# A change to a kernel

A Trainium2 kernel in Tile. Each change is traced through the code before it is run; then its result is given, and at the end why.

## The inputs

From the reference program:

~~~python
D_MODEL = 1024
BATCH = 1
SEQ = 2048
DEPTH = 1
MIX_WIDTH = D_MODEL
CONV_WIDTH = MIX_WIDTH // 2
SGU_WIDTH = MIX_WIDTH - CONV_WIDTH
HEAD_DIM = 64
CONV_HEADS = CONV_WIDTH // HEAD_DIM
SGU_HEADS = SGU_WIDTH // HEAD_DIM
CONV_K = 3
CHUNK = 128
IN_COLS = 3 * CONV_WIDTH + 2 * SGU_WIDTH
D_FF = ((8 * D_MODEL // 3 + 255) // 256) * 256
N_MOD = 6
EPS = 1e-6
kernel_name = "hybrid_shortconv_chunked_sgu_adaln"
_first_inputs = setup_inputs
_narrow_inputs = setup_inputs
_drawn_inputs = setup_inputs
def setup_inputs(seed: int = 0) -> dict:
    key = jax.random.key(seed)
    ks = jax.random.split(key, 20)
    f32 = jnp.float32
    nrm = lambda k, shape, scale: jax.random.normal(k, shape, f32) * scale
    gain = lambda k, shape: 1.0 + 0.02 * jax.random.normal(k, shape, f32)
    return {
        "x": nrm(ks[0], (BATCH, SEQ, D_MODEL), 1.0),
        "c": nrm(ks[1], (BATCH, D_MODEL), 1.0),
        "w_mod": nrm(ks[2], (DEPTH, D_MODEL, N_MOD * D_MODEL), D_MODEL ** -0.5),
        "b_mod": nrm(ks[3], (DEPTH, N_MOD * D_MODEL), 0.01),
        "norm_mix": gain(ks[4], (DEPTH, D_MODEL)),
        "w_in": nrm(ks[5], (DEPTH, D_MODEL, IN_COLS), D_MODEL ** -0.5),
        "conv_w": nrm(ks[6], (DEPTH, CONV_K, CONV_WIDTH), CONV_K ** -0.5),
        "v_norm": gain(ks[7], (DEPTH, SGU_WIDTH)),
        "w_s": nrm(ks[8], (DEPTH, SGU_HEADS, CHUNK, CHUNK), CHUNK ** -0.5),
        "b_s": gain(ks[9], (DEPTH, SGU_HEADS, CHUNK)),
        "out_norm_a": gain(ks[10], (DEPTH, CONV_WIDTH)),
        "out_norm_b": gain(ks[11], (DEPTH, SGU_WIDTH)),
        "w_out": nrm(ks[12], (DEPTH, MIX_WIDTH, D_MODEL), MIX_WIDTH ** -0.5),
        "norm_ffn": gain(ks[13], (DEPTH, D_MODEL)),
        "w_up": nrm(ks[14], (DEPTH, D_MODEL, 2 * D_FF), D_MODEL ** -0.5),
        "w_down": nrm(ks[15], (DEPTH, D_FF, D_MODEL), D_FF ** -0.5),
        "norm_final": gain(ks[16], (D_MODEL,)),
    }
def setup_inputs(seed=0):
    import zlib
    import numpy as np
    out = dict(_first_inputs(seed))
    spreads = {}
    factors = {'b_mod': 3.433,
     'norm_mix': 3.884,
     'v_norm': 8.0,
     'b_s': 8.0,
     'out_norm_a': 7.032,
     'out_norm_b': 7.067,
     'norm_ffn': 4.388,
     'norm_final': 2.906}
    for name, (base, spread) in spreads.items():
        noise = np.random.default_rng([zlib.crc32(name.encode()), seed]).standard_normal(out[name].shape)
        drawn = base * np.exp(spread * noise) if base else spread * noise
        out[name] = __import__('jax').numpy.asarray(drawn.astype(out[name].dtype))
    for name, factor in factors.items():
        out[name] = (out[name] * factor).astype(out[name].dtype)
    return out
def setup_inputs(seed=0):
    out = dict(_narrow_inputs(seed))
    wider = {'v_norm': 6.12, 'b_s': 4.27, 'out_norm_a': 3.33, 'out_norm_b': 3.36, 'norm_final': 3.24}
    for name, times in wider.items():
        mean = out[name].mean()
        out[name] = (mean + times * (out[name] - mean)).astype(out[name].dtype)
    return out
def setup_inputs(seed=0):
    import zlib
    import numpy as np
    out = dict(_drawn_inputs(seed))
    spreads = {}
    factors = {}
    for name, (base, spread) in spreads.items():
        noise = np.random.default_rng([zlib.crc32(name.encode()), seed]).standard_normal(out[name].shape)
        drawn = base * np.exp(spread * noise) if base else spread * noise
        out[name] = __import__('jax').numpy.asarray(drawn.astype(out[name].dtype))
    for name, factor in factors.items():
        out[name] = (out[name] * factor).astype(out[name].dtype)
    return out
~~~

## The kernel

This version passes the check below.

~~~python
from contextlib import ExitStack, nullcontext
import concourse.bass as bass
import concourse.tile as tile
from concourse import mybir
from concourse.masks import make_identity
from concourse._compat import with_exitstack
F32 = mybir.dt.float32
F32R = mybir.dt.float32r
AF = mybir.ActivationFunctionType
ALU = mybir.AluOpType
P = 128
S = 2048
D = 1024
CW = 512
FF = 2816
HD = 64
NH = 8
Q = 512
NQ = S // Q
NB = 2
QB = NQ // NB
KT = D // P
CT = CW // P
NJ = FF // P
NPR = NJ // 2
EPS = 1e-6
HS = 0.375 ** 0.2
V_NMIX, V_NFFN, V_NFIN, V_ONA, V_ONB, V_CW, V_BMOD, V_BS = 0, 8, 16, 24, 28, 32, 44, 92
NVEC = 100
U_CONV, U_V, U_U, U_OUT, U_FF = 0, 12, 16, 20, 28
NU = U_FF + 3 * NJ
LEFT = {"P1": "A11", "P2": "A12", "P3": "S4", "P4": "A22", "P5": "S1", "P6": "S2", "P7": "S3"}
RIGHT = {"P1": "B11", "P2": "B21", "P3": "B22", "P4": "T4", "P5": "T1", "P6": "T2", "P7": "T3"}
RIGHTS = tuple(RIGHT.values())
@with_exitstack
def trunk_kernel(
    ctx: ExitStack,
    tc: tile.TileContext,
    xT: bass.AP,
    crow: bass.AP,
    wpair: bass.AP,
    wmodT: bass.AP,
    vecs: bass.AP,
    vnorm: bass.AP,
    wsT: bass.AP,
    wts: bass.AP,
    outT: bass.AP,
):
    nc = tc.nc
    const = ctx.enter_context(tc.tile_pool(name="const", bufs=1))
    pool = ctx.enter_context(tc.tile_pool(name="pool", bufs=1))
    psum = ctx.enter_context(tc.tile_pool(name="psum", bufs=8, space=bass.MemoryType.PSUM))
    gd = [{n: tc.dram_tile([P, NB, Q], F32, name=f"gd_{p}_{n}") for n in RIGHTS} for p in range(NPR)]
    sd = [tc.dram_tile([P, 4, 512], F32, name=f"sd_{p}") for p in range(NPR)]
    hd = [{n: tc.dram_tile([P, 4, Q], F32, name=f"hd_{b}_{n}") for n in RIGHTS} for b in range(NB)]
    xd = [[tc.dram_tile([P, 4, Q], F32, name=f"xd_{b}_{k}") for k in range(4)] for b in range(NB)]
    rd = [[tc.dram_tile([P, Q], F32, name=f"rd_{b}_{i}") for i in range(QB)] for b in range(NB)]
    def ps_tile(name):
        return psum.tile([P, Q], F32, tag="ps", name=name)
    def panel(name, shape, dt=F32R):
        return pool.tile(shape, dt, tag="panel", name=name, bufs=14)
    def xslot(name, shape, dt=F32):
        return pool.tile(shape, dt, tag="x", name=name, bufs=4)
    def wslot(name):
        return pool.tile([P, 2, 512], F32R, tag="w", name=name, bufs=6)
    def rawslot(name):
        return pool.tile([P, 1024], F32, tag="raw", name=name, bufs=4)
    def tmx(name):
        return pool.tile([P, Q + 2], F32, tag="t", name=name, bufs=17)
    def tmp(name):
        return tmx(name)[:, :Q]
    vec = const.tile([P, NVEC], F32, name="vec")
    ident = const.tile([P, P], F32, name="ident")
    ones_r = {n: const.tile([P, P], F32R, name=f"ones_{n}") for n in (D, CW)}
    for n, ones in ones_r.items():
        nc.vector.memset(ident, 1.0 / n)
        nc.vector.tensor_copy(ones, ident)
    ones_d = ones_r[D].bitcast(F32)
    eps_t = const.tile([P, 1], F32, name="eps_t")
    nc.vector.memset(eps_t, EPS * HS ** -2)
    make_identity(nc, ident)
    mod = const.tile([P, 48], F32, name="mod")
    gain = const.tile([P, 2, KT], F32, name="gain")
    halo = const.tile([P, CT, 2], F32, name="halo")
    nc.vector.memset(halo, 0.0)
    vn_b = const.tile([P, CW], F32, name="vn_b")
    def vcol(i):
        return vec[:, i:i + 1]
    def gcol(dt):
        return mod[:, 40 + dt:41 + dt]
    def rsqrt_into(r, ms, n):
        nc.scalar.activation(r, ms, AF.Abs_reciprocal_sqrt, bias=eps_t, scale=HS ** -2)
        y = tmp("y")[:, :n]
        a = tmp("a")[:, :n]
        nc.vector.tensor_mul(y, r, r)
        nc.vector.scalar_tensor_tensor(out=y, in0=ms, scalar=EPS, in1=y, op0=ALU.add, op1=ALU.mult)
        nc.vector.scalar_tensor_tensor(
            out=a, in0=y, scalar=-10.0 / 3.0 * HS ** 2, in1=y, op0=ALU.add, op1=ALU.mult
        )
        nc.vector.scalar_tensor_tensor(out=r, in0=a, scalar=5.0 * HS ** 4, in1=r, op0=ALU.add, op1=ALU.mult)
    def square_into(acc, src, first, add=None):
        if first:
            square = nc.scalar.activation(acc, src, AF.Square)
        else:
            sq = tmp("sq")[:, :src.shape[-1]]
            square = nc.scalar.activation(sq, src, AF.Square)
            (add or nc.vector).tensor_add(acc, acc, sq)
        return square.ins
    def rms_finish(ms, n, name):
        r = tmp(f"R_{name}")[:, :n]
        rsqrt_into(r, ms, n)
        return r
    def rms_sum(sums, name, add=None):
        total = sums[0]
        for t in sums[1:]:
            (add or nc.gpsimd).tensor_add(total, total, t)
        hi, lo = [pool.tile([P, Q + 2], F32R, tag="t", name=f"{k}_{name}", bufs=17)[:, :Q] for k in ("hi", "lo")]
        nc.scalar.copy(hi, total)
        nc.vector.tensor_sub(lo, total, hi.bitcast(F32))
        return hi, lo
    def rms_rows(halves, n, name):
        ms = ps_tile(f"ms_{name}")
        for k, h in enumerate(halves):
            nc.tensor.matmul(ms, ones_r[n], h, start=k == 0, stop=k == 1)
        return rms_finish(ms, Q, name)
    def split(dst, src, sub=None):
        nc.scalar.copy(dst[:, 0, :], src)
        (sub or nc.vector).tensor_sub(dst[:, 1, :], src, dst[:, 0, :].bitcast(F32))
    last = {}
    def load_raw(u, name):
        raw = rawslot(f"raw_{name}")
        last["load"] = nc.sync.dma_start(raw, wts[u]).ins
        return raw
    def halves(u, name, slot=None):
        raw = load_raw(u, name)
        out = []
        for k in range(2):
            w = (slot or wslot)(f"w_{name}_{k}")
            split(w, raw[:, k * 512:k * 512 + 512])
            out.append(w)
        return out
    def mm3(ps, l_hi, l_lo, r_hi, r_lo, start, stop, onto=False):
        nc.tensor.matmul(ps, l_hi, r_hi, start=start, stop=False, skip_group_check=onto)
        nc.tensor.matmul(ps, l_hi, r_lo, start=False, stop=False, skip_group_check=onto)
        nc.tensor.matmul(ps, l_lo, r_hi, start=False, stop=stop, skip_group_check=onto)
    def project(ps, ws, hq, kts=range(KT)):
        for kt in kts:
            w = ws[kt // 4]
            ksl = slice(kt % 4 * P, kt % 4 * P + P)
            mm3(ps, w[:, 0, ksl], w[:, 1, ksl], hq[kt][:, 0, :], hq[kt][:, 1, :], kt == 0, kt == KT - 1)
    cw = xslot("cw", [P, 2, D])
    cb = cw[:, 0, :]
    def add_bias(t):
        nc.vector.tensor_add(mod[:, t:t + 1], mod[:, t:t + 1], vcol(V_BMOD + t))
    def modulation(t, w):
        nc.vector.scalar_tensor_tensor(
            out=w, in0=w, scalar=1.0, in1=cb, op0=ALU.mult, op1=ALU.mult, accum_out=mod[:, t:t + 1]
        )
        add_bias(t)
    def gains(i, g0, kt):
        nc.vector.scalar_tensor_tensor(
            out=gain[:, i, kt:kt + 1], in0=mod[:, 24 * i + 8 + kt:24 * i + 9 + kt], scalar=1.0,
            in1=vcol(g0 + kt), op0=ALU.add, op1=ALU.mult,
        )
    todo = list(range(16, 48))
    def more_modulation(n):
        for _ in range(min(n, len(todo))):
            t = todo.pop(0)
            raw = rawslot(f"wm_{t}")
            nc.sync.dma_start(raw, wmodT[t - 16])
            modulation(t, raw)
            if 32 <= t < 40:
                gains(1, V_NFFN, t - 32)
    def scaled(dst, src, r, i, kt):
        nc.vector.scalar_tensor_tensor(
            out=dst, in0=src, scalar=gain[:, i, kt:kt + 1], in1=r, op0=ALU.mult, op1=ALU.mult
        )
    def shifted(h, u, i, kt):
        sh = mod[:, 24 * i + kt:24 * i + kt + 1]
        nc.scalar.activation(h[:, 0, :], u, AF.Identity, bias=sh)
        nc.vector.scalar_tensor_tensor(
            out=h[:, 1, :], in0=u, scalar=sh, in1=h[:, 0, :].bitcast(F32), op0=ALU.add, op1=ALU.subtract
        )
    def load_x(q):
        xs = []
        for kt in range(KT):
            xt = tmx(f"xin_{q}_{kt}")[:, :Q]
            nc.sync.dma_start(xt, xT[q, :, kt, :])
            xs.append(xt)
        return xs
    def x_squares(q, xs, add=None):
        acc = tmp(f"acc_sx_{q}")
        for kt in range(KT):
            square_into(acc, xs[kt], kt == 0, add)
        return acc
    def hi_lo_views(name, n):
        out = []
        for k in range(n // 2):
            t = panel(f"{name}_{k}", [P, 2, 2, Q])
            out += [t[:, 0], t[:, 1]]
        return out
    class Inputs:
        def __init__(self, q):
            self.q, self.h, self.t = q, [], None
        def add(self, src, r, kt, busy=False):
            if kt % 2 == 0:
                self.t = panel(f"h_{self.q}_{kt}", [P, 2, 2, Q])
            h = self.t[:, kt % 2]
            if busy:
                nc.gpsimd.tensor_mul(src, src, r)
                nc.scalar.activation(src, src, AF.Identity, bias=mod[:, kt:kt + 1], scale=gain[:, 0, kt:kt + 1])
                split(h, src)
            else:
                u = tmp(f"u_{self.q}_{kt}")
                scaled(u, src, r, 0, kt)
                shifted(h, u, 0, kt)
            self.h.append(h)
            return h
    class Conv:
        def __init__(self, b):
            self.b = b
            self.ya = None
            self.begun = set()
        def gate(self, ct, i, cg, hc, bg):
            b = self.b
            if self.ya is None:
                self.ya = [xslot(f"ya_{b}_{k}", [P, 4, Q]) for k in range(QB)]
                self.acc = [tmp(f"acc_sa_{b}_{k}") for k in range(QB)]
            cgs = tmp(f"cg_{b}_{ct}_{i}")
            nc.scalar.copy(cgs, cg)
            z = tmx(f"z_{b}_{ct}_{i}")
            nc.vector.tensor_copy(z[:, 0:2], halo[:, ct, :])
            nc.vector.tensor_mul(z[:, 2:], hc, cgs)
            nc.vector.tensor_copy(halo[:, ct, :], z[:, Q:Q + 2])
            t = tmp(f"cv_{b}_{ct}_{i}")
            nc.scalar.mul(t, z[:, 0:Q], vcol(V_CW + ct))
            for k in (1, 2):
                nc.vector.scalar_tensor_tensor(
                    out=t, in0=z[:, k:k + Q], scalar=vcol(V_CW + 4 * k + ct), in1=t,
                    op0=ALU.mult, op1=ALU.add,
                )
            y = self.ya[i][:, ct, :]
            nc.vector.tensor_mul(y, bg, t)
            square_into(self.acc[i], y, i not in self.begun)
            self.begun.add(i)
        def total(self):
            self.sums = [rms_sum([acc], f"a{self.b}_{i}") for i, acc in enumerate(self.acc)]
        def normalise(self, i):
            r = rms_rows(self.sums[i], CW, f"a{self.b}_{i}")
            for ct in range(CT):
                nc.vector.tensor_mul(self.ya[i][:, ct, :], self.ya[i][:, ct, :], r)
        def split(self, i):
            views = hi_lo_views(f"ya_{self.b}_{i}", CT)
            for ct in range(CT):
                scaled_split(views[ct], self.ya[i][:, ct, :], vcol(V_ONA + ct))
            return views
    def scaled_split(h, src, col):
        nc.scalar.mul(h[:, 0, :], src, col)
        nc.vector.scalar_tensor_tensor(
            out=h[:, 1, :], in0=src, scalar=col, in1=h[:, 0, :].bitcast(F32), op0=ALU.mult, op1=ALU.subtract
        )
    def token_rms(t, name):
        n = Q // P
        ms = pool.tile([P, n], F32, tag="ms", name=f"ms_{name}", bufs=1)
        for c in range(n):
            sq = tmp(f"sq_{name}")
            nc.scalar.activation(sq, t[:, c, :], AF.Square, accum_out=ms[:, c:c + 1])
        nc.vector.tensor_scalar_mul(ms, ms, 1.0 / CW)
        r = pool.tile([P, n], F32, tag="rt", name=f"rt_{name}", bufs=2)
        rsqrt_into(r, ms, n)
        return r
    def token_major(u0, hqs, outs, name, after=lambda kt: None):
        pss = [[ps_tile(f"{name}_{i}_{c}") for c in range(Q // P)] for i in range(len(hqs))]
        for kt in range(KT):
            if kt % 2 == 0:
                ws = halves(u0 + kt // 2, f"{name}_{kt // 2}")
            w = ws[kt % 2]
            for i, hq in enumerate(hqs):
                for c in range(Q // P):
                    csl = slice(c * P, c * P + P)
                    mm3(pss[i][c], hq[kt][:, 0, csl], hq[kt][:, 1, csl], w[:, 0, :], w[:, 1, :],
                        kt == 0, kt == KT - 1)
            after(kt)
        for i, out in enumerate(outs):
            for c in range(Q // P):
                nc.scalar.activation(out[:, c, :], pss[i][c], AF.Gelu_apprx_tanh)
    def spatial_gate(u, vn, ws_sb, name):
        for hp in range(NH // 2):
            ps = ps_tile(f"mx_{name}_{hp}").rearrange("p (h c d) -> p h c d", h=2, d=HD)
            for k in range(2):
                h = 2 * hp + k
                dsl = slice(h * HD, h * HD + HD)
                nc.tensor.matmul(ps[:, k], ws_sb[:, h * P:h * P + P], vn[:, :, dsl], start=True, stop=True)
            for k in range(2):
                h = 2 * hp + k
                dsl = slice(h * HD, h * HD + HD)
                nc.vector.scalar_tensor_tensor(
                    out=u[:, :, dsl], in0=ps[:, k], scalar=vcol(V_BS + h), in1=u[:, :, dsl],
                    op0=ALU.add, op1=ALU.mult,
                )
        r = token_rms(u, f"y_{name}")
        for c in range(Q // P):
            nc.vector.tensor_scalar_mul(u[:, c, :], u[:, c, :], r[:, c:c + 1])
    def channel_major(y, name):
        out = hi_lo_views(f"yb_{name}", CT)
        for ct in range(CT):
            ps = ps_tile(f"tr_{name}_{ct}")
            for c in range(Q // P):
                csl = slice(c * P, c * P + P)
                nc.tensor.transpose(ps[:, csl], y[:, c, ct * P:ct * P + P], ident)
            scaled_split(out[ct], ps, vcol(V_ONB + ct))
        return out
    def spatial_weights(dst):
        nc.sync.dma_start(dst.rearrange("p (h i) -> p h i", h=NH), wsT)
        nc.gpsimd.affine_select(
            out=dst.rearrange("p (h i) -> p h i", h=NH), in_=dst.rearrange("p (h i) -> p h i", h=NH),
            compare_op=ALU.is_ge, fill=0.0, base=0, pattern=[[0, NH], [1, P]], channel_multiplier=-1,
        )
    def mixer(b, hT, conv, ws_sb, step):
        vn = [panel(f"v_{b}_{i}", [P, 4, Q], F32) for i in range(QB)]
        conv.total()
        token_major(U_V, hT, vn, f"v{b}", lambda kt: (more_modulation(2), step()))
        for i in range(QB):
            conv.normalise(i)
        for i, v in enumerate(vn):
            r = token_rms(v, f"v{b}_{i}")
            for c in range(Q // P):
                nc.vector.scalar_tensor_tensor(
                    out=v[:, c, :], in0=v[:, c, :], scalar=r[:, c:c + 1], in1=vn_b, op0=ALU.mult, op1=ALU.mult
                )
        us = [panel(f"u_{b}_{i}", [P, 4, Q], F32) for i in range(QB)]
        y = []
        token_major(U_U, hT[:1], us[:1], f"u{b}_0", lambda kt: (more_modulation(1), step()))
        spatial_gate(us[0], vn[0], ws_sb, f"{b}_0")
        y.append(conv.split(0))
        def after(kt):
            step()
            if kt == 5:
                y[0] += channel_major(us[0], f"{b}_0")
        token_major(U_U, hT[1:], us[1:], f"u{b}_1", after)
        spatial_gate(us[1], vn[1], ws_sb, f"{b}_1")
        y.append(conv.split(1))
        return y, lambda: channel_major(us[1], f"{b}_1")
    def out_proj(b, y, late, step):
        xt = [xslot(f"x1_{b}_{k}", [P, 2, 2, Q]) for k in range(4)]
        for k in range(4):
            for d in range(2):
                nc.sync.dma_start(xt[k][:, d], xT[QB * b:QB * b + QB, :, 2 * k + d, :].rearrange("q p c -> p q c"))
        x1 = [xt[dt // 2][:, dt % 2] for dt in range(KT)]
        for i in range(QB):
            acc = tmp(f"s1_{b}_{i}")
            for dt in range(KT):
                ws = halves(U_OUT + dt, f"o{b}_{i}_{dt}")
                ps = ps_tile(f"o{b}_{i}_{dt}")
                project(ps, ws, y[i])
                x = x1[dt][:, i]
                nc.vector.scalar_tensor_tensor(
                    out=x, in0=ps, scalar=mod[:, 16 + dt:17 + dt], in1=x, op0=ALU.mult, op1=ALU.add
                )
                nc.sync.dma_start(xd[b][dt // 2][:, 2 * (dt % 2) + i, :], x)
                if dt < KT - 1:
                    square_into(acc, x, dt == 0)
                else:
                    sq = tmp("sq")
                    nc.scalar.activation(sq, x, AF.Square)
                if (i, dt) == (0, 1):
                    y[1] += late()
                step()
            late_rms.append((b, i, rms_sum([acc, sq], f"1{b}_{i}")))
    late_rms = []
    def finish_rms():
        for b, i, sums in late_rms:
            r = rms_rows(sums, D, f"1{b}_{i}")
            nc.sync.dma_start(rd[b][i], r)
        late_rms.clear()
    class Late:
        def __init__(self):
            self.stores = []
        def put(self, dst, t):
            self.stores.append((dst, t))
        def flush(self):
            with tc.issue_after(last["load"]):
                for dst, t in self.stores:
                    nc.sync.dma_start(dst, t)
            self.stores = []
    def ffn_inputs(b):
        late = Late()
        def put(name, kt, t):
            late.put(hd[b][name][:, kt, :], t)
        def get(i, kt):
            t = tmp(f"b_{b}_{i}_{kt}")
            nc.sync.dma_start(t, xd[b][kt // 2][:, 2 * (kt % 2) + i, :])
            return t
        def scale(i, t):
            nc.gpsimd.tensor_mul(t, t, rs[i])
        def shift(kt, t):
            nc.scalar.activation(
                t, t, AF.Identity, bias=mod[:, 24 + kt:25 + kt], scale=gain[:, 1, kt:kt + 1]
            )
        rs = [tmp(f"r_{b}_{i}") for i in range(QB)]
        for i in range(QB):
            nc.sync.dma_start(rs[i], rd[b][i])
        yield
        for kt in range(4):
            late.flush()
            b11, t1 = get(0, kt), get(1, kt)
            yield
            scale(0, b11)
            scale(1, t1)
            yield
            shift(kt, b11)
            shift(kt, t1)
            put("B11", kt, b11)
            t2 = get(1, kt + 4)
            yield
            late.flush()
            nc.gpsimd.tensor_sub(t1, t1, b11)
            put("T1", kt, t1)
            scale(1, t2)
            yield
            late.flush()
            shift(kt + 4, t2)
            put("B22", kt, t2)
            b21 = get(0, kt + 4)
            yield
            late.flush()
            scale(0, b21)
            yield
            shift(kt + 4, b21)
            put("B21", kt, b21)
            nc.gpsimd.tensor_sub(t2, t2, t1)
            put("T2", kt, t2)
            yield
            late.flush()
            nc.gpsimd.tensor_sub(b11, t2, b11)
            put("T3", kt, b11)
            yield
            late.flush()
            nc.gpsimd.tensor_sub(b21, b21, t2)
            put("T4", kt, b21)
            yield
        late.flush()
    def down_sums():
        late = Late()
        def get(p, name):
            t = tmp(f"{name}_d{p}")
            u = U_FF + 3 * (2 * p + int(name[2]) - 1) + 2
            nc.sync.dma_start(t, wts[u][:, 512 * (int(name[1]) - 1):][:, :512])
            return t
        def put(p, name, t):
            late.put(sd[p][:, ("S2", "S1", "S4", "S3").index(name), :], t)
        for p in range(NPR):
            a21, a22, a11 = [get(p, n) for n in ("A21", "A22", "A11")]
            nc.gpsimd.tensor_add(a21, a21, a22)
            put(p, "S1", a21)
            nc.gpsimd.tensor_sub(a11, a21, a11)
            put(p, "S2", a11)
            yield
            late.flush()
            nc.gpsimd.tensor_sub(a22, a22, a11)
            put(p, "S3", a22)
            a12 = get(p, "A12")
            nc.gpsimd.tensor_sub(a12, a12, a11)
            put(p, "S4", a12)
            yield
            late.flush()
    ORDER_UP = ("P1", "P5", "P6", "P2", "P7", "P3", "P4")
    BACKGROUND_0, BACKGROUND_1 = (1, 2, 4, 5), (2, 5)
    ORDER_DOWN = ("P1", "P6", "P7", "P4", "P5", "P3", "P2")
    class Panel:
        def __init__(self, b):
            self.b, self.t = b, {}
        def load(self, name):
            self.raw = []
            for kt in range(4):
                raw = tmp(f"raw_{name}_{self.b}_{kt}")
                nc.sync.dma_start(raw, hd[self.b][name][:, kt, :])
                self.raw.append(raw)
        def split(self, name):
            self.t[name] = hi_lo_views(f"{name}_{self.b}", 4)
            for kt in range(4):
                split(self.t[name][kt], self.raw[kt])
        def steps(self):
            for p in ORDER_UP:
                self.load(RIGHT[p])
                yield
                self.split(RIGHT[p])
                yield
    class Up:
        def __init__(self, b, j, t):
            self.b, self.j, self.t = b, j, t
            self.w, self.ps = {}, {}
            self.rg, self.ru = [load_raw(U_FF + 3 * j + k, f"gu{b}_{j}_{k}") for k in range(2)]
            self.sx = {}
        def put(self, name, src):
            if name[0] == "A":
                self.w[name] = wslot(f"{name}_{self.b}_{self.j}")
            else:
                k = "S1S2S3S4".index(name) // 4
                if k not in self.sx:
                    self.sx[k] = xslot(f"ws_{self.b}_{self.j}_{k}", [P, 2, 2, 512], F32R)
                self.w[name] = self.sx[k][:, int(name[1]) % 2]
            split(self.w[name], src)
        def weights(self, p):
            a11, a12, a21, a22 = self.rg[:, :512], self.rg[:, 512:], self.ru[:, :512], self.ru[:, 512:]
            if p == "P1":
                self.put("A11", a11)
                nc.gpsimd.tensor_add(a21, a21, a22)
                nc.gpsimd.tensor_sub(a11, a21, a11)
            elif p == "P5":
                self.put("S1", a21)
                nc.gpsimd.tensor_sub(a21, a22, a11)
            elif p == "P6":
                self.put("S2", a11)
            elif p == "P2":
                self.put("A12", a12)
                nc.gpsimd.tensor_sub(a12, a12, a11)
            elif p == "P7":
                self.put("S3", a21)
            elif p == "P3":
                self.put("S4", a12)
            else:
                self.put("A22", a22)
        def product(self, p):
            n = f"{self.b}_{self.j}"
            bank = {"P5": "d", "P3": "d", "P2": "e"}.get(p, "a")
            first = p in ("P1", "P5", "P2")
            if first:
                self.ps[bank] = ps_tile(f"gu{n}_{bank}")
            ps = self.ps[bank]
            w, t = self.w[LEFT[p]], self.t[RIGHT[p]]
            for kt in range(4):
                ksl = slice(kt * P, kt * P + P)
                mm3(ps, w[:, 0, ksl], w[:, 1, ksl], t[kt][:, 0, :], t[kt][:, 1, :],
                    first and kt == 0, kt == 3, not first)
            return getattr(self, "after_" + p)()
        def copy(self, name, bank):
            t = tmp(f"{name}_{self.b}_{self.j}")
            return t, nc.scalar.copy(t, self.ps[bank]).ins
        def after_P1(self):
            self.s, ins = self.copy("s", "a")
            return ins
        def after_P5(self):
            self.c22, ins = self.copy("c22", "d")
            return ins
        def after_P6(self):
            self.u, ins = self.copy("u", "a")
            return ins
        def after_P2(self):
            nc.vector.tensor_add(self.s, self.ps["e"], self.s)
            return nc.scalar.activation(self.s, self.s, AF.Silu).ins
        def after_P7(self):
            return nc.vector.tensor_add(self.c22, self.ps["a"], self.c22).ins
        def after_P3(self):
            nc.vector.tensor_add(self.u, self.ps["d"], self.u)
            nc.scalar.activation(self.u, self.u, AF.Silu)
            return nc.vector.tensor_mul(self.c22, self.c22, self.u).ins
        def after_P4(self):
            return nc.vector.tensor_mul(self.s, self.ps["a"], self.s).ins
    class Pair:
        def __init__(self, b, p, t):
            self.b, self.p = b, p
            self.us = [Up(b, 2 * p + k, t) for k in range(2)]
        def weights(self, prod):
            for u in self.us:
                u.weights(prod)
        def product(self, prod):
            for u in self.us:
                ins = u.product(prod)
            return ins
        def put(self, name, g):
            nc.sync.dma_start(gd[self.p][name][:, self.b, :], g)
        def sums(self):
            (b11, t1), (b21, b22) = [(u.s, u.c22) for u in self.us]
            nc.gpsimd.tensor_sub(t1, t1, b11)
            self.t2 = tmp(f"t2_{self.b}_{self.p}")
            nc.gpsimd.tensor_sub(self.t2, b22, t1)
        def stores(self):
            (b11, t1), (b21, b22) = [(u.s, u.c22) for u in self.us]
            for name, g in (("B11", b11), ("B21", b21), ("B22", b22), ("T1", t1), ("T2", self.t2)):
                self.put(name, g)
            nc.gpsimd.tensor_sub(b11, self.t2, b11)
            nc.gpsimd.tensor_sub(b21, b21, self.t2)
        def last_stores(self):
            self.put("T3", self.us[0].s)
            self.put("T4", self.us[1].s)
    def ups(panels, begin, backgrounds):
        todo = [(b, p) for b in range(NB) for p in range(NPR)]
        pair, before = begin, None
        for n, (b, p) in enumerate(todo):
            after = Pair(*todo[n + 1], panels[todo[n + 1][0]].t) if n + 1 < len(todo) else None
            bg = backgrounds[b]
            due = pair.due
            for k, prod in enumerate(ORDER_UP):
                ins = pair.product(prod)
                with tc.issue_after(ins):
                    if k == 0 and due:
                        pair.weights(due)
                    if k and after:
                        after.weights(ORDER_UP[k - 1])
                if p == NPR - 1 and b + 1 < NB:
                    if k:
                        panels[b + 1].split(RIGHT[ORDER_UP[k - 1]])
                    panels[b + 1].load(RIGHT[prod])
                elif p == 0 and b and k == 0:
                    panels[b].split(RIGHT[ORDER_UP[-1]])
                if before:
                    if k == 0:
                        before.sums()
                    if k == 3:
                        with tc.issue_after(last["load"]):
                            before.stores()
                    if k == 5:
                        with tc.issue_after(last["load"]):
                            before.last_stores()
                if k in (BACKGROUND_0, BACKGROUND_1)[b]:
                    next(bg, None)
            if after:
                after.due = ORDER_UP[-1]
            if p == NPR - 1:
                for _ in bg:
                    pass
            before, pair = pair, after
        return before
    def down(last_pair):
        x, ps = [[] for _ in range(NB)], {}
        fs = [Finish(b, x[b]) for b in range(NB)]
        def left(prod, p):
            w = wslot(f"{LEFT[prod]}_d{p}")
            name = LEFT[prod]
            if name[0] == "A":
                src = wts[U_FF + 3 * (2 * p + int(name[2]) - 1) + 2][:, 512 * (int(name[1]) - 1):][:, :512]
            else:
                src = sd[p][:, ("S2", "S1", "S4", "S3").index(name), :]
            raw = tmp(f"raw_{name}_d{p}")
            last["load"] = nc.sync.dma_start(raw, src).ins
            split(w, raw)
            return w
        def right(prod, p):
            t = panel(f"{RIGHT[prod]}_d{p}", [P, 2, NB * Q])
            raw = rawslot(f"raw_{RIGHT[prod]}_d{p}")
            nc.sync.dma_start(raw, gd[p][RIGHT[prod]].rearrange("p b q -> p (b q)"))
            split(t, raw)
            return [t[:, :, b * Q:b * Q + Q] for b in range(NB)]
        def products(prod, p, b, w, t, first, ss=range(4)):
            for s in ss:
                ssl = slice(s * P, s * P + P)
                mm3(ps[b, s], w[:, 0, ssl], w[:, 1, ssl], t[:, 0, :], t[:, 1, :],
                    first and p == 0, p == NPR - 1, not first)
        def update(b, s, hi, i):
            dt = s + 4 * hi
            nc.vector.scalar_tensor_tensor(
                out=x[b][dt][:, i], in0=ps[b, s], scalar=gcol(dt), in1=x[b][dt][:, i], op0=ALU.mult, op1=ALU.add
            )
        lands = {"P1": (0, 0), "P6": (0, 1), "P7": (1, 1), "P4": (1, 0), "P5": (1, 1), "P3": (0, 1)}
        early = {("P1", p): (left("P1", p), right("P1", p)) for p in range(3)}
        last_pair.sums()
        last_pair.stores()
        last_pair.last_stores()
        for prod in ORDER_DOWN[:-1]:
            first = prod in ("P1", "P5")
            if first:
                for b in range(NB):
                    for s in range(4):
                        ps[b, s] = ps_tile(f"d_{prod}_{b}_{s}")
            for p in range(NPR):
                w, t = early.pop((prod, p), None) or (left(prod, p), right(prod, p))
                for b in range(NB):
                    products(prod, p, b, w, t[b], first)
                if prod == "P1" and 2 <= p < 10:
                    b, k = (p - 2) % 2, (p - 2) // 2
                    xt = (panel if b else xslot)(f"x2_{b}_{k}", [P, 2, 2, Q], F32)
                    with tc.issue_after(last["load"]):
                        nc.sync.dma_start(xt.rearrange("p a q c -> p (a q) c"), xd[b][k])
                    x[b] += [xt[:, 0], xt[:, 1]]
                if p in (3, 7) and prod in ("P5", "P3"):
                    fs[p // 4].squares(int(prod == "P3"), range(4, KT))
            for b in range(NB):
                for s in range(4):
                    update(b, s, *lands[prod])
        lag = 6
        rights, lefts = {}, {}
        for n in range(NPR + lag):
            while len(rights) < min(n + 3, NPR):
                rights[len(rights)] = right("P2", len(rights))
            for b in range(NB):
                p = n - b * lag
                for k in range(5 if n == NPR + 1 else 3):
                    if 0 <= p + k < NPR and (b, p + k) not in lefts:
                        lefts[b, p + k] = left("P2", p + k)
                if p == 0:
                    for s in range(4):
                        ps[b, s] = ps_tile(f"d_P2_{b}_{s}")
                if 0 <= p < NPR - 3 * b:
                    products("P2", p, b, lefts[b, p], rights[p][b], True)
            if n == 0:
                for f in fs:
                    f.squares(1, range(4))
                    f.add_up(1)
            if n in (2, 4):
                fs[n // 2 - 1].normalise(1)
            if n == NPR - 1:
                for s in range(4):
                    update(0, s, 0, 0)
                    fs[0].square(0, s)
                fs[0].add_up(0, nc.vector)
            if n == NPR + 1:
                fs[0].normalise(0, spare=True)
        for s in range(4):
            for p in range(NPR - 3, NPR):
                products("P2", p, 1, lefts[1, p], rights[p][1], True, [s])
            update(1, s, 0, 0)
            fs[1].square(0, s)
            if s < 3:
                nc.vector.tensor_add(fs[1].sums[0][0], fs[1].sums[0][0], fs[1].sums[0][s + 1])
        ms = ps_tile("ms_last")
        nc.tensor.matmul(ms, ones_d, fs[1].sums[0][0], start=True, stop=False)
        nc.tensor.matmul(ms, ones_d, fs[1].sums[0][4], start=False, stop=True)
        fs[1].normalise(0, rms_finish(ms, Q, "last"))
    class Finish:
        def __init__(self, b, x):
            self.b, self.x, self.sums, self.total = b, x, {}, {}
        def add_up(self, i, add=None):
            self.total[i] = rms_sum(self.sums[i], f"f{self.b}_{i}", add)
        def square(self, i, dt):
            sq = tmp("sq")
            nc.scalar.activation(sq, self.x[dt][:, i], AF.Square)
            self.sums.setdefault(i, []).append(sq)
        def squares(self, i, dts=range(KT)):
            acc = tmp(f"sf_{self.b}_{i}")
            for dt in dts:
                square_into(acc, self.x[dt][:, i], dt == dts[0], nc.gpsimd)
            self.sums.setdefault(i, []).append(acc)
        def normalise(self, i, r=None, spare=False):
            if r is None:
                r = rms_rows(self.total[i], D, f"f{self.b}_{i}")
            for dt in range(KT):
                xi = self.x[dt][:, i]
                if spare:
                    nc.scalar.mul(xi, xi, vcol(V_NFIN + dt))
                    nc.gpsimd.tensor_mul(xi, xi, r)
                else:
                    nc.vector.scalar_tensor_tensor(
                        out=xi, in0=xi, scalar=vcol(V_NFIN + dt), in1=r, op0=ALU.mult, op1=ALU.mult
                    )
                nc.sync.dma_start(outT[QB * self.b + i, :, dt, :], xi)
    def start():
        n = 8
        nc.scalar.activation(mod[:, 0:1], eps_t, AF.Silu)
        c_sb = rawslot("c_sb")[:1, :]
        nc.sync.dma_start(c_sb, crow)
        xs = load_x(0)
        nc.sync.dma_start(vec, vecs)
        cps = [ps_tile(f"c_{k}") for k in range(2)]
        for k in range(2):
            nc.tensor.matmul(cps[k], ones_d[:1, :], c_sb[:, k * Q:k * Q + Q], start=True, stop=True)
        ms = ps_tile("ms_x0")
        conv = Conv(0)
        pss = [ps_tile(f"c0_{u}_0") for u in range(n)]
        acc = tmp("sx_0")
        for kt in range(KT):
            square = square_into(acc, xs[kt], kt == 0)
            if kt in (3, 5):
                k = (kt - 3) // 2
                with tc.issue_after(square):
                    nc.scalar.activation(cb[:, k * Q:k * Q + Q], cps[k], AF.Silu, scale=float(D))
        nc.tensor.matmul(ms, ones_d, acc, start=True, stop=True)
        h0 = Inputs(0)
        for kt in range(KT):
            pair = xslot(f"wp_{kt}", [P, 2, D])
            nc.sync.dma_start(pair, wpair[kt])
            raw = rawslot(f"raw_c0_k{kt}")
            nc.sync.dma_start(
                raw.rearrange("p (u c) -> p u c", u=n),
                wts[U_CONV:U_CONV + n, :, kt * P:kt * P + P].rearrange("u p c -> p u c"),
            )
            if kt == 0:
                nc.gpsimd.tensor_mul(pair[:, 0, :], pair[:, 0, :], cb)
                nc.scalar.activation(pair[:, 0, :], pair[:, 0, :], AF.Copy, accum_out=mod[:, 0:1])
            else:
                with tc.issue_after(head) if kt == 1 else nullcontext():
                    modulation(kt, pair[:, 0, :])
            with tc.issue_after(head) if kt == 1 else nullcontext():
                modulation(8 + kt, pair[:, 1, :])
            gains(0, V_NMIX, kt)
            w = panel(f"c0_k{kt}", [P, 2, 1024])
            split(w, raw, nc.gpsimd)
            if kt == 0:
                r = rms_finish(ms, Q, "x0")
                with tc.issue_after(nc.cur_bb.bb.instructions[-1]):
                    add_bias(0)
            h = h0.add(xs[kt], r, kt)
            head = nc.cur_bb.bb.instructions[-1]
            for u in range(n):
                sl = slice(u * P, u * P + P)
                mm3(pss[u], w[:, 0, sl], w[:, 1, sl], h[:, 0, :], h[:, 1, :], kt == 0, kt == KT - 1)
        xs = []
        for k in range(2):
            half = panel(f"x_1_{k}", [P, 4, Q], F32)
            nc.sync.dma_start(half, xT[1, :, 4 * k:4 * k + 4, :])
            xs += [half[:, t, :] for t in range(4)]
        total = rms_sum([x_squares(1, xs)], "x1")
        row = {(u, 0): ps for u, ps in enumerate(pss)}
        def unit(u, i, h, ws=None):
            ws = ws or halves(U_CONV + u, f"c0_{u}_{i}")
            row[u, i] = ps_tile(f"c0_{u}_{i}")
            project(row[u, i], ws, h)
        def gate(ct, i):
            conv.gate(ct, i, *[row[3 * ct + k, i] for k in range(3)])
        gate(0, 0)
        gate(1, 0)
        unit(8, 0, h0.h)
        r = rms_rows(total, D, "x1")
        h1 = Inputs(1)
        for kt in range(KT):
            h1.add(xs[kt], r, kt)
        gate(2, 0)
        spatial_weights(cw[:, 1, :])
        nc.sync.dma_start(vn_b, vnorm.partition_broadcast(P))
        for u in (9, 10, 11):
            unit(u, 0, h0.h)
        gate(3, 0)
        for u in (9, 10, 11, 8, 6, 7, 0, 1, 2, 3, 4, 5):
            unit(u, 1, h1.h)
            more_modulation(1)
            if u in (11, 7, 2, 5):
                gate(u // 3, 1)
        return [h0.h, h1.h], conv, cw[:, 1, :]
    def prepare(b, hT):
        for i in range(QB):
            q = QB * b + i
            with tc.issue_after(last["load"]):
                xs = load_x(q)
            yield
            h = Inputs(q)
            hT.append(h.h)
            acc = tmp(f"sx_{q}")
            for kt in range(KT):
                square_into(acc, xs[kt], kt == 0, nc.gpsimd)
                yield
            total = rms_sum([acc], f"x{q}")
            for _ in range(4):
                yield
            r = rms_rows(total, D, f"x{q}")
            for kt in range(KT):
                h.add(xs[kt], r, kt, True)
                yield
    def restart(b, hT, step):
        conv = Conv(b)
        ws_sb = xslot(f"ws_{b}", [P, D])
        spatial_weights(ws_sb)
        for ct in range(CT):
            ws = [halves(U_CONV + 3 * ct + k, f"c{b}_{ct}_{k}") for k in range(3)]
            for i in range(QB):
                row = []
                for k in range(3):
                    ps = ps_tile(f"c{b}_{3 * ct + k}_{i}")
                    project(ps, ws[k], hT[i])
                    row.append(ps)
                conv.gate(ct, i, *row)
                step()
            if ct == 0:
                finish_rms()
        return hT, conv, ws_sb
    def stepper(g, n=1):
        return lambda: [next(g, None) for _ in range(n)]
    hT, conv, ws_sb = start()
    h0, hT = hT, []
    def later():
        for _ in range(14):
            yield
        yield from prepare(1, hT)
    g = later()
    y, late = mixer(0, h0, conv, ws_sb, stepper(g))
    out_proj(0, y, late, stepper(g, 2))
    for _ in g:
        pass
    g = ffn_inputs(0)
    step = stepper(g)
    restart_step = lambda: None if late_rms else step()
    hT, conv, ws_sb = restart(1, hT, restart_step)
    y, late = mixer(1, hT, conv, ws_sb, stepper(g, 2))
    for _ in g:
        pass
    panels = [Panel(b) for b in range(NB)]
    def begin():
        yield from panels[0].steps()
    g = begin()
    out_proj(1, y, late, stepper(g))
    for _ in g:
        pass
    first = Pair(0, 0, panels[0].t)
    for prod in ORDER_UP:
        first.weights(prod)
    first.due = None
    def inputs():
        finish_rms()
        yield from ffn_inputs(1)
    down(ups(panels, first, [inputs(), down_sums()]))
def _columns(a):
    return a.reshape(-1, P).T
def _k_tiles(w):
    return w.reshape(-1, P, w.shape[1]).transpose(1, 0, 2)
def _layouts(x, c, w_mod, b_mod, norm_mix, w_in, conv_w, v_norm, w_s, b_s,
             out_norm_a, out_norm_b, w_out, norm_ffn, w_up, w_down, norm_final):
    import numpy as np
    units = []
    for ct in range(CT):
        for k in (1, 2, 0):
            o = k * CW + ct * P
            units.append(_k_tiles(w_in[0][:, o:o + P]))
    for o in (2048, 1536):
        for k in range(4):
            units.append(_k_tiles(w_in[0][2 * k * P:(2 * k + 2) * P, o:o + CW]))
    for dt in range(KT):
        units.append(_k_tiles(w_out[0][:, dt * P:dt * P + P]))
    for j in range(NJ):
        units.append(_k_tiles(w_up[0][:, j * P:j * P + P]))
        units.append(_k_tiles(w_up[0][:, FF + j * P:FF + j * P + P]))
        units.append(w_down[0][j * P:j * P + P])
    pairs = w_mod[0].T.reshape(6, KT, P, D)[:2].transpose(1, 2, 0, 3)
    vecs = np.concatenate(
        [_columns(norm_mix[0]), _columns(norm_ffn[0]), _columns(norm_final), _columns(out_norm_a[0]),
         _columns(out_norm_b[0]), _columns(conv_w[0].reshape(-1)), _columns(b_mod[0]), b_s[0].T], axis=1)
    return {
        "xT": x[0].T.reshape(KT, P, NQ, Q).transpose(2, 1, 0, 3),
        "crow": c[0],
        "wpair": pairs,
        "wmodT": w_mod[0].T.reshape(48, P, D)[16:],
        "vecs": vecs,
        "vnorm": v_norm[0],
        "wsT": w_s[0].transpose(2, 0, 1),
        "wts": np.stack([u.reshape(P, 1024) for u in units]),
    }
def kernel(**inputs):
    import numpy as np
    import concourse.bacc as bacc
    from concourse.bass_utils import run_bass_kernel_spmd
    nc = bacc.Bacc("TRN2", target_bir_lowering=False, num_devices=1, dynamic_dma_scratch_size=1024)
    arrays, args = {}, []
    for name, a in _layouts(**{k: np.asarray(v) for k, v in inputs.items()}).items():
        a = np.ascontiguousarray(a)
        arrays[f"in_{name}"] = a
        args.append(nc.dram_tensor(f"in_{name}", a.shape, mybir.dt.from_np(a.dtype), kind="ExternalInput").ap())
    out = nc.dram_tensor("outT", (NQ, P, KT, Q), F32, kind="ExternalOutput").ap()
    with tile.TileContext(nc) as tc:
        trunk_kernel(tc, *args, out)
    r = run_bass_kernel_spmd(nc, [arrays], core_ids=[0])
    got = r.results[0]["outT"]
    return np.ascontiguousarray(got.transpose(0, 3, 2, 1)).reshape(1, S, D)
~~~

## The check

Each version is built for the chip and then run in the instruction-level simulator with its race detector on. The run must end, and the outputs must be finite and agree with the reference within bounds. A version can fail by a data race, a semaphore race, a deadlock, NaN or inf, wrong values, a read of memory that it has not written, or a refusal by the build. The simulator fills memory that was never written with NaN and refuses most reads of bytes that still belong to an earlier tile. Tile gives a tile its slot at its first write; tiles of one tag take their slots in the order in which the code first writes them, while other ready work may be reordered; a deadlock over slots is found when the kernel is built.

## Change 1, to the kernel above

~~~diff
--- before.py
+++ after.py
@@ -693,12 +693,12 @@
                         ps[b, s] = ps_tile(f"d_P2_{b}_{s}")
                 if 0 <= p < NPR - 3 * b:
                     products("P2", p, b, lefts[b, p], rights[p][b], True)
-            if n == 0:
-                for f in fs:
-                    f.squares(1, range(4))
-                    f.add_up(1)
             if n in (2, 4):
-                fs[n // 2 - 1].normalise(1)
+                fs[n // 2 - 1].squares(1, range(4))
+            if n in (3, 5):
+                fs[n // 2 - 1].add_up(1)
+            if n in (6, 8):
+                fs[n // 2 - 3].normalise(1)
             if n == NPR - 1:
                 for s in range(4):
                     update(0, s, 0, 0)
@@ -711,11 +711,11 @@
                 products("P2", p, 1, lefts[1, p], rights[p][1], True, [s])
             update(1, s, 0, 0)
             fs[1].square(0, s)
-            if s < 3:
-                nc.vector.tensor_add(fs[1].sums[0][0], fs[1].sums[0][0], fs[1].sums[0][s + 1])
+            if s in (1, 2):
+                nc.vector.tensor_add(fs[1].sums[0][0], fs[1].sums[0][0], fs[1].sums[0][s])
         ms = ps_tile("ms_last")
-        nc.tensor.matmul(ms, ones_d, fs[1].sums[0][0], start=True, stop=False)
-        nc.tensor.matmul(ms, ones_d, fs[1].sums[0][4], start=False, stop=True)
+        for k in (0, 3, 4):
+            nc.tensor.matmul(ms, ones_d, fs[1].sums[0][k], start=k == 0, stop=k == 4)
         fs[1].normalise(0, rms_finish(ms, Q, "last"))
     class Finish:
         def __init__(self, b, x):
@@ -778,9 +778,9 @@
                 nc.gpsimd.tensor_mul(pair[:, 0, :], pair[:, 0, :], cb)
                 nc.scalar.activation(pair[:, 0, :], pair[:, 0, :], AF.Copy, accum_out=mod[:, 0:1])
             else:
-                with tc.issue_after(head) if kt == 1 else nullcontext():
+                with tc.issue_after(head):
                     modulation(kt, pair[:, 0, :])
-            with tc.issue_after(head) if kt == 1 else nullcontext():
+            with tc.issue_after(head) if kt else nullcontext():
                 modulation(8 + kt, pair[:, 1, :])
             gains(0, V_NMIX, kt)
             w = panel(f"c0_k{kt}", [P, 2, 1024])
@@ -812,13 +812,16 @@
         unit(8, 0, h0.h)
         r = rms_rows(total, D, "x1")
         h1 = Inputs(1)
-        for kt in range(KT):
-            h1.add(xs[kt], r, kt)
-        gate(2, 0)
-        spatial_weights(cw[:, 1, :])
-        nc.sync.dma_start(vn_b, vnorm.partition_broadcast(P))
-        for u in (9, 10, 11):
-            unit(u, 0, h0.h)
+        for u in (9, 10, 11, None):
+            for _ in range(2):
+                kt = len(h1.h)
+                h1.add(xs[kt], r, kt)
+            if u:
+                unit(u, 0, h0.h)
+            if u == 9:
+                gate(2, 0)
+                spatial_weights(cw[:, 1, :])
+                nc.sync.dma_start(vn_b, vnorm.partition_broadcast(P))
         gate(3, 0)
         for u in (9, 10, 11, 8, 6, 7, 0, 1, 2, 3, 4, 5):
             unit(u, 1, h1.h)
@@ -894,6 +897,8 @@
         first.weights(prod)
     first.due = None
     def inputs():
+        for _ in range(2):
+            yield
         finish_rms()
         yield from ffn_inputs(1)
     down(ups(panels, first, [inputs(), down_sums()]))
~~~

### Trace

1. Diff, in order.
 - `down`, P2 loop: squares of row 1 move from n=0 to n=2,4. `add_up(1)` moves to n=3,5, and `normalise(1)` from n=2,4 to n=6,8. Tags "t" (17 slots) and "ps" (8 banks).
 - Tail: vector adds for s=1,2 with index `s`; three matmuls k=0,3,4 into `ms_last`.
 - `start`, modulation: `issue_after(head)` now for all kt>0.
 - `start`, second row: `h1.add` spread in pairs over units 9, 10, 11 and None; `gate(2, 0)`, `spatial_weights` and the `vn_b` load now follow unit 9.
 - `inputs()`: two empty yields before `finish_rms()`.

2. Indices of the moved calls. n=2 gives `2//2-1` = 0 and n=4 gives 1. n=3 gives 0 and n=5 gives 1. n=6 gives `6//2-3` = 0 and n=8 gives 1. Each Finish gets squares, then the sum, then the scaling. `sums[1]` already holds the dt 4..7 accumulator from prod P3 (p=3 for fs[0], p=7 for fs[1]). x[b][0..3][:, 1] gets its last update from P3's `lands` (0, 1), before this loop, and P2 updates only `(s, 0, 0)`. So the values are right.

3. Does `normalise(1)` at n=6 find a PSUM bank? `rms_rows` first does `ms = ps_tile(...)`, a [128, 512] fp32 tile, one 2 KiB bank, in a tag of 8 slots. Who holds banks then:
 - n=0, b=0, p=0: `ps[b, s] = ps_tile(f"d_P2_{b}_{s}")`, 4 banks, written by the products of n=0..10.
 - n=6, b=1: `p = n - b * lag` = 0, so four more tiles are made, and `0 <= 0 < 8` makes `products` write them. 4 banks more, total 8.
 - These stand in the `for b` loop, ahead of `if n in (6, 8)`, so d_P2_1_0..3 are first written before `ms_f0_1` in the code's order.
 Before the change the ms tiles came at n=2 and n=4, when only d_P2_0's four banks were held. Now the request is for a ninth.

4. When does a bank come back? d_P2_0_s is last read by `update(0, s, 0, 0)` at n=NPR-1=10, which needs `products("P2", p, 0, ...)` through p=10. d_P2_1_s is last read at the tail, after p=8..10 for b=1. So `ms_f0_1` waits for at least one update of n=10.

5. Question: can the scheduler put the ms matmuls off and run the b=0 products of n=7..10 ahead, since ready work may be reordered? The matmuls write banks they already hold, so "ps" ordering does not stop them. Their operands decide it. For b=0, lefts are made with k=0..2: at n=6 they reach p=8. `left("P2", 9)` is made at n=7 and `left("P2", 10)` at n=8, both behind n=6's `normalise(1)`.
 Each left does `raw = tmp(f"raw_{name}_d{p}")`, tag "t". `normalise` at n=6 calls `rms_finish`, whose `r = tmp(...)`, `y` and `a` are also tag "t". Tiles of one tag are first written in code order, so raw for p=9 cannot be written before `R_f0_1`, `y` and `a`.
 `R_f0_1` is first written by `nc.scalar.activation(r, ms, ...)`, which reads ms.

6. The cycle closes:
 - ms_f0_1 needs a bank, so it needs `update(0, s, 0, 0)`.
 - The update needs b=0 products at p=9 and 10.
 - Those need lefts (0, 9) and (0, 10), whose raw tiles stand behind R_f0_1 in tag "t".
 - R_f0_1 needs ms_f0_1 written.
 Free slots in "t" do not help; order blocks it, not space. Could lefts 9 and 10 have been made earlier? The exception `5 if n == NPR + 1` concerns n=12 only. At n=6, b=0 covers p=6,7,8. So no.
 The request at n=8 for fs[1] would also come while all eight are held.

7. Does the passing version's own late use keep clear of this? At n=12 `fs[0].normalise(0, spare=True)` asks for a bank after n=10's updates have released four, so it is served. `ms_last` likewise. The new positions 6 and 8 are the only ones inside the window n=6..10 in which all eight are held.

8. Tail sums. fs[1].sums[0] is [acc, sq0, sq1, sq2, sq3]. s=1 adds index 1 (sq0) and s=2 adds index 2 (sq1), both already appended. The matmuls add indices 0, 3 and 4. Every term enters once; `start` is at k=0 and `stop` at k=4, fp32 operands throughout. Correct.

9. `issue_after(head)` for kt ≥ 2. `head` is the last instruction of the previous `h0.add`, the Vector write of `h[:, 1]`. It depends on gains and shift of kt-1 only, never on `modulation(kt)`. No cycle. For kt=0 the first branch and `nullcontext()` avoid the undefined name.

10. `h1.add` in pairs: `kt = len(h1.h)` runs 0..7 over four trips, and `self.t` is made on even kt. All eight views exist before `unit(9, 1, h1.h)`. Banks: after gates 0 and 1, rows 6, 7 and 8 hold three, plus ms_x1 and unit 9, five at most before `gate(2, 0)`. `spatial_weights` fills `cw[:, 1, :]` before the mixer uses it, and `cb` is the other half. Fine.

11. Two yields in `inputs()`: `finish_rms` moves from k=1 to k=4 of the first pair. Four "t" tiles (hi, lo twice) stay about one extra stretch beside s, c22 and u of two Ups: about 10 of 17. At k=4 each Up holds a and d, four banks, leaving room for ms. `rd` is still stored before `ffn_inputs(1)` loads it, in the same generator.

12. Weighing: the arithmetic and the other hunks hold. The bank request at n=6 has no way out, given in-order first writes in tag "t", on any schedule. Forecast: the build finds a slot deadlock around `ms_f0_1` and the P2 banks, before simulation begins.

Verdict before the run: it deadlocks (chance of passing: 4 in 100).

### Result

The version deadlocked.

~~~text
DeadlockException: Deadlock detected!
Tile ms_f0_1_14377 (needed by I-14378, InstMatmult from kernel.py::124) is waiting for a slot of tag 'ps' of pool 'psum' (bufs=8); all of that tag's slots are held by d_P2_0_0_14166, d_P2_0_1_14167, d_P2_0_2_14168, d_P2_0_3_14169, d_P2_1_0_14361, d_P2_1_1_14362, d_P2_1_2_14363, d_P2_1_3_14364.
If the tiles on a line above must be live at the same time, raise bufs= for their tag or give some of them another tag.
  line 951, in kernel: with tile.TileContext(nc) as tc:
~~~

## Why change 1 failed

Another version passed the same check. Against the failing version:

~~~diff
--- before.py
+++ after.py
@@ -693,12 +693,12 @@
                         ps[b, s] = ps_tile(f"d_P2_{b}_{s}")
                 if 0 <= p < NPR - 3 * b:
                     products("P2", p, b, lefts[b, p], rights[p][b], True)
-            if n in (2, 4):
-                fs[n // 2 - 1].squares(1, range(4))
-            if n in (3, 5):
-                fs[n // 2 - 1].add_up(1)
-            if n in (6, 8):
-                fs[n // 2 - 3].normalise(1)
+            if n in (1, 2):
+                fs[n - 1].squares(1, range(4), (nc.gpsimd, nc.vector)[n - 1])
+            if n in (2, 3):
+                fs[n - 2].add_up(1, (nc.gpsimd, nc.vector)[n - 2])
+            if n in (4, 5):
+                fs[n - 4].normalise(1)
             if n == NPR - 1:
                 for s in range(4):
                     update(0, s, 0, 0)
@@ -726,10 +726,10 @@
             sq = tmp("sq")
             nc.scalar.activation(sq, self.x[dt][:, i], AF.Square)
             self.sums.setdefault(i, []).append(sq)
-        def squares(self, i, dts=range(KT)):
+        def squares(self, i, dts=range(KT), add=None):
             acc = tmp(f"sf_{self.b}_{i}")
             for dt in dts:
-                square_into(acc, self.x[dt][:, i], dt == dts[0], nc.gpsimd)
+                square_into(acc, self.x[dt][:, i], dt == dts[0], add or nc.gpsimd)
             self.sums.setdefault(i, []).append(acc)
         def normalise(self, i, r=None, spare=False):
             if r is None:
~~~

`rms_rows` asks for `ms_f0_1` with tag `ps`, which has `bufs=8`. The change moved `fs[0].normalise(1)` to n=6. In that trip the `for b` loop runs first: b=1 gives `p = n - b * lag` = 0, so `ps_tile(f"d_P2_{b}_{s}")` adds four tiles to the four of b=0. The message lists exactly these eight as holders, with `ms_f0_1` waiting.

No bank comes free before `update(0, s, 0, 0)` at n=10, which needs the b=0 products of p=9 and 10. Their `left` calls stand at n=7 and n=8. Each first writes a `tmp` tile, and tiles of one tag are first written in code order, behind `R_f0_1`, which reads `ms_f0_1`. The message states the full tag; the rest of the cycle follows from the code and the check's slot rule.

The repair's `if n in (4, 5): fs[n - 4].normalise(1)` removes it: only the four d_P2_0 banks are held then, so each ms tile finds one. The squares and `add_up(1)` move to n=1..3 and still precede it. This is a cure, since the full-bank window n=6..10 is avoided. The earlier kernel used n=2 and n=4, also outside it.

On a chip. The build stops while the instructions are being ordered, so no program exists and nothing reaches a chip.

The trace in hindsight. The forecast was right, and for the real cause. Steps 3 to 6 decided it: four plus four banks at n=6, and the lefts for p=9 and 10 queued behind `R_f0_1`. Step 9 is false in its words "depends on gains and shift of kt-1 only": `h0.add` also reads `xs[kt-1]` and `r`, through `scaled(u, src, r, 0, kt)`. Its conclusion, that `head` never needs `modulation(kt)`, stands.

The passing version keeps the tail sums, `issue_after(head)`, the paired `h1.add` and the two yields, so the doubts in steps 8 to 11 are settled for this check. The second request, at n=8, was not run.

To carry over. When a PSUM tile request is moved later in a software-pipelined loop, count the banks held in that very trip, including those the lagging stage opens earlier in the same trip. Then check whether the work that frees one is queued behind the request in another tag.
